# A change to a kernel

A Trainium2 kernel in Tile. Each change is traced through the code before it is run; then its result is given, and at the end why.

## The inputs

From the reference program:

~~~python
D_MODEL = 1024
BATCH = 1
SEQ = 1024
DEPTH = 1
MIX_WIDTH = D_MODEL
M_HEADS = 4
M_HEAD_DIM = (MIX_WIDTH // 2) // M_HEADS
M_WIDTH = M_HEADS * M_HEAD_DIM
CONV_WIDTH = 4
CHUNK = 64
D_HEADS = 4
D_HEAD_DIM = (MIX_WIDTH // 2) // (2 * D_HEADS)
D_WIDTH = D_HEADS * 2 * D_HEAD_DIM
Q_BLOCK = 128
P_HEADS = 8
N_KEYS = 128
N_EXPERTS = N_KEYS * N_KEYS
P_TOPK = 16
P_QUERY_DIM = 256
P_HALF = P_QUERY_DIM // 2
TOKEN_BLOCK = 128
EPS = 1e-6
NEG = -1e30
kernel_name = "hybrid_mlstm_diffattn_peer_block"
_drawn_inputs = setup_inputs
def setup_inputs(seed: int = 0) -> dict:
    key = jax.random.key(seed)
    ks = jax.random.split(key, 24)
    L, D = DEPTH, D_MODEL
    n_in = 4 * M_WIDTH + 2 * M_HEADS + 3 * D_WIDTH
    nrm = lambda k, shape, s: jax.random.normal(k, shape, jnp.float32) * s
    f_bias = jnp.linspace(3.0, 6.0, M_HEADS, dtype=jnp.float32)
    gate_b = jnp.concatenate([
        nrm(ks[7], (L, M_HEADS), 0.1),
        f_bias[None, :] + nrm(ks[8], (L, M_HEADS), 0.1)], axis=-1)
    return {
        "x": nrm(ks[0], (BATCH, SEQ, D), 1.0),
        "c": nrm(ks[1], (BATCH, D), 1.0),
        "ada_w": nrm(ks[2], (L, D, 6 * D), 0.5 * D ** -0.5),
        "ada_b": nrm(ks[3], (L, 6 * D), 0.02),
        "norm1_g": 1.0 + nrm(ks[4], (L, D), 0.02),
        "w_in": nrm(ks[5], (L, D, n_in), D ** -0.5),
        "conv_w": nrm(ks[6], (L, CONV_WIDTH, 2 * M_WIDTH), CONV_WIDTH ** -0.5),
        "conv_b": nrm(ks[9], (L, 2 * M_WIDTH), 0.02),
        "mlstm_gate_b": gate_b,
        "mlstm_norm_g": 1.0 + nrm(ks[10], (L, M_WIDTH), 0.02),
        "lambda_q1": nrm(ks[11], (L, D_HEAD_DIM), 0.1),
        "lambda_k1": nrm(ks[12], (L, D_HEAD_DIM), 0.1),
        "lambda_q2": nrm(ks[13], (L, D_HEAD_DIM), 0.1),
        "lambda_k2": nrm(ks[14], (L, D_HEAD_DIM), 0.1),
        "diff_norm_g": 1.0 + nrm(ks[15], (L, 2 * D_HEAD_DIM), 0.02),
        "w_out": nrm(ks[16], (L, MIX_WIDTH, D), MIX_WIDTH ** -0.5),
        "norm2_g": 1.0 + nrm(ks[17], (L, D), 0.02),
        "peer_w_query": nrm(ks[18], (L, D, P_HEADS * P_QUERY_DIM), D ** -0.5),
        "peer_sub_keys": nrm(ks[19], (L, P_HEADS, 2, N_KEYS, P_HALF), P_HALF ** -0.5),
        "peer_u": nrm(ks[20], (L, N_EXPERTS, D), D ** -0.5),
        "peer_v": nrm(ks[21], (L, N_EXPERTS, D), 0.1),
        "final_g": 1.0 + nrm(ks[22], (D,), 0.02),
    }
def setup_inputs(seed=0):
    import zlib
    import numpy as np
    out = dict(_drawn_inputs(seed))
    spreads = {}
    factors = {'ada_b': 3.179,
     'norm1_g': 8.0,
     'conv_b': 26.708,
     'mlstm_norm_g': 8.0,
     'lambda_q1': 3.076,
     'lambda_k1': 8.0,
     'lambda_q2': 8.0,
     'lambda_k2': 8.0,
     'diff_norm_g': 8.0,
     'norm2_g': 8.0,
     'peer_w_query': 3.554,
     'peer_sub_keys': 3.564,
     'peer_u': 3.933,
     'peer_v': 3.54,
     'final_g': 8.096}
    for name, (base, spread) in spreads.items():
        noise = np.random.default_rng([zlib.crc32(name.encode()), seed]).standard_normal(out[name].shape)
        drawn = base * np.exp(spread * noise) if base else spread * noise
        out[name] = __import__('jax').numpy.asarray(drawn.astype(out[name].dtype))
    for name, factor in factors.items():
        out[name] = (out[name] * factor).astype(out[name].dtype)
    return out
~~~

## The kernel

This version passes the check below. Parts that the changes do not touch are left out, as marked.

~~~python
import math
from contextlib import ExitStack, contextmanager
import concourse.bass as bass
import concourse.tile as tile
from concourse import mybir
from concourse._compat import with_exitstack
F32 = mybir.dt.float32
F32R = mybir.dt.float32r
F16 = mybir.dt.float16
BF16 = mybir.dt.bfloat16
I32 = mybir.dt.int32
U32 = mybir.dt.uint32
U16 = mybir.dt.uint16
AF = mybir.ActivationFunctionType
OP = mybir.AluOpType
AX = mybir.AxisListType.X
PSUM = bass.MemoryType.PSUM
DRAM = bass.MemoryType.DRAM
P = 128
T = 1024
D = 1024
NC = D // P
EPS = 1e-6
NEG = -1e30
HM = 4
HD = 4
PH = 8
TOPK = 16
LAM0 = 0.8 - 0.6 * math.exp(0.0)
ROWN = [TOPK // (i + 1) for i in range(TOPK)]
# ... lines 31 to 37 stand in the diff
PD = 300000
NBM = max(GROUPS)
def bcast(ap, n=P):
    return bass.AP(tensor=ap.tensor, offset=ap.offset, ap=[[0, n]] + [list(e) for e in ap.ap[1:]])
@with_exitstack
def kernel_body(ctx: ExitStack, tc: tile.TileContext, x, c_col, ada_w, ada_b, ada_bc, n1c,
# ... lines 44 to 56 stand in the diff
        by_tag.update({t: fl for t in ("sv", "si", "s2", "cand", "fv", "fp", "c2", "pos", "sf", "ds", "ii", "jj", "zz",
                                       "g", "ef", "t8")})
        def tile(self, shape, dtype, tag="", **kw):
            return self.by_tag.get(tag, fe).tile(shape, dtype, **({"tag": tag} if tag else {}), **kw)
    fr = Front()
    pv3 = pv.rearrange("(i j) d -> i j d", j=P)
    J, JG = 4, 8
# ... lines 64 to 71 stand in the diff
    nc.vector.tensor_scalar(ident, jp, 0.0, None, op0=OP.is_equal)
    identb = con.tile([P, P], BF16, name="identb")
    nc.vector.tensor_copy(identb, ident)
    mask_lt = con.tile([P, P], BF16, name="mask_lt")
    nc.vector.tensor_scalar(mask_lt, jp, 0.0, NEG, op0=OP.is_lt, op1=OP.mult)
    mask_gt = con.tile([P, P], BF16, name="mask_gt")
    nc.vector.tensor_scalar(mask_gt, jp, 0.0, NEG, op0=OP.is_gt, op1=OP.mult)
    ones = con.tile([P, P], F32, name="ones")
    nc.vector.memset(ones, 1.0)
    sel1 = ones[0:HM, :]
    nid4 = con.tile([HM, HM], F32, name="nid4")
    nc.vector.tensor_scalar(nid4, ident[0:HM, 0:HM], -1.0, None, op0=OP.mult)
# ... lines 84 to 93 left out
    cc = con.tile([P, NC], F32, name="cc")
    nc.sync.dma_start(cc, c_col)
    sc = con.tile([P, NC], F32, name="sc")
# ... lines 97 to 99 left out
    n1 = con.tile([P, NC], F32, name="n1")
    nc.sync.dma_start(n1, n1c)
    n2 = con.tile([P, NC], F32, name="n2")
# ... lines 103 to 117 left out
    lmb = fr.tile([P, 4, 64], F32, tag="t2", name="lmb", bufs=T2)
    for i, l in enumerate((lq1, lk1, lq2, lk2)):
        nc.sync.dma_start(lmb[:, i, :], bcast(l))
    lsum = con.tile([P, 2], F32, name="lsum")
    ljunk = fr.tile([P, 64], F32, tag="t2", name="ljunk", bufs=T2)
    for i in range(2):
        nc.vector.scalar_tensor_tensor(ljunk, lmb[:, 2 * i], 1.0, lmb[:, 2 * i + 1], op0=OP.mult,
                                       op1=OP.mult, accum_out=lsum[:, i:i + 1])
# ... lines 126 to 131 left out
    rows_d = {k: drm.tile([1, D], F32, name=f"row_{k}") for k in ("g1", "g2", "a2", "b2")}
    def mod_sum(g, out):
        tmp = fr.tile([P, 512], F32, tag="t2", name="mtmp", bufs=T2)
        for cb in range(NC):
            w = fr.tile([P, 512], F32, tag="wr", name="wmod", bufs=WB)
# ... lines 137 to 141 left out
            yield
        out.append(tmp)
    def mod_col(g, tmp):
        ps = gbank("ps_mod")
# ... lines 146 to 148 left out
    def mod_row(g, tmp, key, mulrow):
        ps = gbank("ps_modr")
        nc.tensor.matmul(ps[0:1], ones[:, 0:1], tmp, start=True, stop=True)
        r = fr.tile([1, 3, 512], F32, tag="t8", name="mrow", bufs=T8)
# ... lines 153 to 155 left out
        if mulrow is not None:
# ... lines 157 to 159 left out
    def row_tile(src, name):
        r = fr.tile([P, D], F32, tag="kv", name=name, bufs=KV)
# ... lines 162 to 164 left out
    A1 = con.tile([P, NC], F32, name="A1")
    B2 = modc[:, 24:32]
    A2 = con.tile([P, NC], F32, name="A2")
    def mod_first():
        for g in range(4):
            o = []
            for _ in mod_sum(g, o):
                pass
            mod_col(g, o[0])
        nc.vector.scalar_tensor_tensor(A1, modc[:, 8:16], 1.0, n1, op0=OP.add, op1=OP.mult)
    def mod_rest():
        for g in range(4, 12):
            o = []
            yield from mod_sum(g, o)
            if 6 <= g < 10:
# ... lines 180 to 186 stand in the diff
    hT_d = drm.tile([P, NC, NDB * P], F32, name="hT_d")
    x1_d = drm.tile([T, D], F32, name="x1_d")
    kd_d = drm.tile([HD, P, T], F32, name="kd_d")
    vd_d = drm.tile([T, 512], F32, name="vd_d")
    h2_d = drm.tile([T, D], F32, name="h2_d")
    Cst = fr.tile([P, HM, 129], F32, name="Cst")
    mst = con.tile([HM, 1], F32, name="mst")
    nc.vector.memset(mst, 0.0)
    hist = con.tile([P, 8, 3], F32, name="hist")
    nc.vector.memset(hist, 0.0)
    Rst = [fr.tile([P, P], F32, name=f"Rst{i}") for i in range(2)]
    for r in Rst:
# ... lines 199 to 206 left out
    def rms_rstd(src, n, name):
        ms = fr.tile([P, 1], F32, tag="ms", name="ms", bufs=4)
        junk = fr.tile([P, D], BF16, tag="t2", name="junk", bufs=T2)
        nc.scalar.activation(junk[:, :n], src, AF.Square, accum_out=ms)
        nc.vector.tensor_scalar(ms, ms, 1.0 / n, EPS, op0=OP.mult, op1=OP.add)
        sq = fr.tile([P, 1], F32, tag="sq", name="sq", bufs=4)
        r = fr.tile([P, 1], F32, tag="rstd", name=name, bufs=4)
        rsqrt(r, ms, sq)
        return r
    def split(hi, lo, full):
        nc.vector.tensor_copy(hi, full)
        nc.gpsimd.tensor_tensor(lo, full, hi, op=OP.subtract)
    def to_T(rows, nb, c, scale, bias, hT, spill=None):
        ps = bank("ps_tr")
# ... lines 221 to 234 stand in the diff
    def proj(wsrc, col, hT, nb, mode, evac):
        n = nb * P
        m = 4 if mode == "T" else nb
        acc = [bank("ps_pj") for _ in range(2)]
# ... lines 239 to 264 stand in the diff
        ig, z, u, e0 = (gs[i // 2][:, i % 2, :n] for i in range(4))
        nc.scalar.activation(ig, ps[0:HM, :n], AF.Identity, bias=gb[0:HM])
        nc.scalar.activation(z, ps[32:32 + HM, :n], AF.Identity, bias=gb[32:32 + HM])
        nc.scalar.activation(u, z, AF.Abs)
        nc.scalar.activation(e0, u, AF.Exp, scale=-1.0)
        nc.scalar.activation(u, e0, AF.Identity, bias=ones[0:HM, 0:1])
        nc.vector.scalar_tensor_tensor(e0, u, -1.0, e0, op0=OP.add, op1=OP.subtract)
        nc.scalar.activation(u, u, AF.Ln)
        nc.vector.scalar_tensor_tensor(z, z, 0.0, e0, op0=OP.min, op1=OP.add)
        nc.vector.tensor_sub(z, z, u)
        for b in range(nb):
            s = slice(b * P, (b + 1) * P)
# ... lines 277 to 280 left out
    def mlstm_chunk(first, b, a_, b_, qT, kT, v, mo, mix):
# ... lines 282 to 286 left out
        nc.vector.tensor_scalar(R[32:32 + HM], M, mst[:, 0:1], -1.0, op0=OP.subtract, op1=OP.mult)
        nc.vector.scalar_tensor_tensor(R[64:64 + HM], M, -1.0, b_[:, s], op0=OP.mult, op1=OP.subtract)
        nc.vector.tensor_scalar(R[96:96 + HM], a_[:, s], M[:, P - 1:P], None, op0=OP.subtract)
        nM = fr.tile([HM, HM, P], F32, tag="t2", name="nM", bufs=T2)
# ... lines 291 to 297 left out
        ps = bank("ps_R")
# ... lines 299 to 307 left out
        yield
# ... lines 309 to 312 left out
        Dw = fr.tile([P, 512], F32, tag="t2", name="Dw", bufs=T2)
        for h in range(HM):
            nc.scalar.activation(Dw[:, h * P:(h + 1) * P], pb[:, h * P:(h + 1) * P], AF.Exp, bias=acol[:, h:h + 1])
# ... lines 316 to 319 left out
        yield
        num = fr.tile([P, HM, 129], F32, tag="t2", name="num", bufs=T2)
        for hh in range(2):
# ... lines 323 to 328 left out
            else:
                p4 = bank("ps_qc")
                for j in range(2):
                    h = 2 * hh + j
                    nc.tensor.matmul(p4[:, j * 129:j * 129 + 129], qT[:, h, s], Cst[:, h, :], start=True, stop=True)
                    nc.scalar.activation(num[:, h], p4[:, j * 129:j * 129 + 129], AF.Copy, scale=inter[:, h:h + 1])
                nc.vector.tensor_add(num[:, 2 * hh:2 * hh + 2], p3[:, 0:258].rearrange("p (j e) -> p j e", j=2),
                                     num[:, 2 * hh:2 * hh + 2])
        yield
# ... lines 338 to 340 left out
        kw = fr.tile([P, 512], F32, tag="t2", name="kw", bufs=T2)
# ... lines 342 to 356 left out
        yield
# ... lines 358 to 362 left out
        hm = fr.tile([P, HM, P], F32, tag="t2", name="hm", bufs=T2)
        nc.vector.tensor_mul(hm, num[:, :, 0:128], dn[:, 1, :, None].to_broadcast([P, HM, P]))
        ms = fr.tile([P, HM], F32, tag="hms", name="hms", bufs=2)
        for h in range(HM):
            nc.vector.scalar_tensor_tensor(num[:, h, 0:128], hm[:, h], 1.0, hm[:, h], op0=OP.mult, op1=OP.mult,
                                           accum_out=ms[:, h:h + 1])
# ... lines 369 to 375 left out
    class Unit:
        pass
    def att_heads(t0, nb, dq, mix):
        ms = fr.tile([P, NBM, HD], F32, tag="ams", name="ams", bufs=1)
        units = []
        for h in range(HD):
            for b in range(nb):
                u = Unit()
                u.h, u.b, u.i, u.end = h, b, t0 + b, t0 + nb
                u.dq, u.mix, u.ms, u.first, u.units = dq, mix, ms, b == 0, units
                units.append(u)
        return units, ms
    def att_load(u):
        kT = fr.tile([P, T], F32, tag="kv", name="akT", bufs=KV)
        nc.sync.dma_start(kT[:, :u.end * P], kd_d[u.h, :, 0:u.end * P])
        vh = fr.tile([P, 8, P], F32, tag="kv", name="avh", bufs=KV)
# ... lines 392 to 395 left out
    def att_S(u):
# ... lines 397 to 402 left out
        e = fr.tile([P, 2, T], F32, tag="t8", name="ae", bufs=T8)
        st = fr.tile([P, 2, 8], F32, tag="ast", name="ast", bufs=3)
        for p in range(2):
            S = []
            for j, (s0, wd) in enumerate(parts):
                ps = bank("ps_S")
                last = j == npt - 1
                nc.tensor.matmul(ps[:, :wd], u.dq[p * 64:(p + 1) * 64, h, b * P:(b + 1) * P],
                                 kT[p * 64:(p + 1) * 64, s0:s0 + wd], start=True, stop=not last)
                if last:
                    nc.tensor.matmul(ps[:, wd - P:wd], identb, mask_gt, start=False, stop=True)
                nc.vector.tensor_reduce(st[:, p, j:j + 1], ps[:, :wd], axis=AX, op=OP.max)
                S.append(ps)
            if npt == 2:
                nc.vector.tensor_max(st[:, p, 0:1], st[:, p, 0:1], st[:, p, 1:2])
            nc.vector.tensor_scalar(st[:, p, 2:3], st[:, p, 0:1], -SCL, None, op0=OP.mult)
            for j, (s0, wd) in enumerate(parts):
                nc.scalar.activation(e[:, p, s0:s0 + wd], S[j][:, :wd], AF.Exp, scale=SCL, bias=st[:, p, 2:3],
                                     accum_out=st[:, p, 4 + j:5 + j])
        if npt == 2:
            nc.vector.tensor_add(st[:, :, 4], st[:, :, 4], st[:, :, 5])
        nc.vector.reciprocal(st[:, :, 6], st[:, :, 4])
        nc.vector.tensor_mul(st[:, 1, 7:8], st[:, 1, 6:7], nlam)
        nc.scalar.activation(e[:, 0, :w], e[:, 0, :w], AF.Copy, scale=st[:, 0, 6:7])
        nc.vector.scalar_tensor_tensor(e[:, 0, :w], e[:, 1, :w], st[:, 1, 7:8], e[:, 0, :w], op0=OP.mult, op1=OP.add)
        u.e = e
    def att_V(u):
        h, b, i, e = u.h, u.b, u.i, u.e
        po = bank("ps_o")
        for s0 in range(0, i + 1, 4):
# ... lines 433 to 436 left out
            aT = fr.tile([P, 512], F32, tag="t2", name="aT", bufs=T2)
            nc.scalar.activation(aT[:, :m * P], pt[:, :m * P], AF.Copy)
# ... lines 439 to 441 left out
        nc.scalar.activation(mv, po[:, :P], AF.Copy)
        junk = fr.tile([P, P], F32, tag="ajunk", name="ajunk", bufs=1)
        nc.vector.scalar_tensor_tensor(junk, mv, 1.0, mv, op0=OP.mult, op1=OP.mult, accum_out=u.ms[:, b, h:h + 1])
# ... lines 445 to 451 left out
    W8 = NBM * P
    class Group:
        pass
    def group(t0, nb):
        o = Group()
        o.t0, o.nb, o.n = t0, nb, nb * P
        o.tr = [slice((t0 + b) * P, (t0 + b + 1) * P) for b in range(nb)]
        return o
    def front_in(o):
        xn = [fr.tile([P, D], F32, tag="rows", name="xn", bufs=RB) for _ in range(o.nb)]
        for b in range(o.nb):
            nc.sync.dma_start(xn[b], x[o.tr[b], :])
            r = rms_rstd(xn[b], D, "r1")
# ... lines 465 to 475 stand in the diff
            o.dq[:, 2 * f:2 * f + 2, :n], pair(ps, n), AF.Copy))
        kst = fr.tile([P, HD, W8], F32, tag="c8", name="kst", bufs=C8)
        proj(w_in, 2568, o.hT, o.nb, "T", lambda f, ps: nc.scalar.activation(
            kst[:, 2 * f:2 * f + 2, :n], pair(ps, n), AF.Copy))
        nc.sync.dma_start(kd_d[:, :, t0 * P:t0 * P + n].rearrange("h p t -> p h t"), kst[:, :, :n])
    def front_proj(o):
        n, nb, t0 = o.n, o.nb, o.t0
        vst = fr.tile([P, NBM, 512], F32, tag="c8", name="vst", bufs=C8)
        proj(w_in, 3080, o.hT, nb, "R", lambda f, ps: nc.scalar.activation(vst[:, f], ps, AF.Copy))
        nc.sync.dma_start(vd_d[t0 * P:t0 * P + n, :].rearrange("(b p) e -> p b e", p=P), vst[:, :nb])
        o.a_, o.b_ = mlstm_rows(o.hT, nb)
        o.qk = []
        for which in range(2):
            pre = fr.tile([P, 4, 3 + W8], F32, tag="c4", name="pre", bufs=2)
            nc.vector.tensor_copy(pre[:, :, 0:3], hist[:, which * 4:which * 4 + 4])
            proj(w_in, which * 512, o.hT, nb, "T", lambda f, ps: nc.scalar.activation(
                pre[:, 2 * f:2 * f + 2, 3:3 + n], pair(ps, n), AF.Copy))
            nc.vector.tensor_copy(hist[:, which * 4:which * 4 + 4], pre[:, :, n:n + 3])
            q = fr.tile([P, HM, W8], F32, tag="c8", name="qk", bufs=C8)
            for f in range(4):
                g = which * 4 + f
                cv = fr.tile([P, W8], F32, tag="t2", name="cv", bufs=T2)
                nc.vector.tensor_scalar(cv[:, :n], pre[:, f, 0:n], cw[:, g, 0:1], None, op0=OP.mult)
                for i in range(1, 4):
                    nc.vector.scalar_tensor_tensor(cv[:, :n], pre[:, f, i:i + n], cw[:, g, i:i + 1], cv[:, :n],
                                                   op0=OP.mult, op1=OP.add)
                nc.scalar.activation(q[:, f, :n], cv[:, :n], AF.Silu, bias=cb_[:, g:g + 1])
            o.qk.append(q)
        o.v = fr.tile([P, NBM, HM, 129], F32, tag="c4", name="v", bufs=2)
        nc.vector.memset(o.v[:, :, :, 128:129], 1.0)
        proj(w_in, 1024, o.hT, nb, "R", lambda f, ps: nc.scalar.activation(
# ... lines 507 to 514 stand in the diff
        units, ams = att_heads(o.t0, nb, o.dq, o.mix)
        def rec():
            for b in range(nb):
                yield from mlstm_chunk(o.t0 + b == 0, b, o.a_, o.b_, o.qk[0], o.qk[1], o.v, o.mo, o.mix)
                yield
        steps = rec()
        att_S(units[0])
# ... lines 522 to 527 stand in the diff
                next(steps, None)
        for _ in steps:
            pass
# ... lines 531 to 537 stand in the diff
        o.x1 = x1
        for b in range(nb):
            nc.sync.dma_start(x1[b], x[o.tr[b], :])
        g1 = row_tile(rows_d["g1"], "g1r")
        def y_evac(half):
            def f_(f, ps):
                y = fr.tile([P, 512], F32, tag="t2", name="y", bufs=T2)
                sl = slice(half * 512, half * 512 + 512)
                nc.vector.tensor_mul(y, ps, g1[:, sl])
                nc.gpsimd.tensor_tensor(x1[f][:, sl], x1[f][:, sl], y, op=OP.add)
            return f_
        for half in range(2):
            proj(w_out, half * 512, mT, nb, "R", y_evac(half))
    def front_norm2(o):
        x1 = o.x1
        for b in range(o.nb):
# ... lines 554 to 560 stand in the diff
            to_T(x1, o.nb, c, A2[:, c:c + 1], B2[:, c:c + 1], o.h2T, spill)
        rows = [b for b in range(o.nb) if o.t0 + b not in DENSE]
        if rows:
            a2 = row_tile(rows_d["a2"], "a2r")
            b2 = row_tile(rows_d["b2"], "b2r")
            for b in rows:
                nc.vector.tensor_mul(x1[b], x1[b], a2)
                nc.vector.tensor_add(x1[b], x1[b], b2)
                nc.sync.dma_start(h2_d[o.tr[b], :], x1[b])
    def front_keys(o):
        n, nb = o.n, o.nb
        sv = [fr.tile([P, 16, TOPK], F32, tag="sv", name="sv", bufs=NBM) for _ in range(nb)]
        si = [fr.tile([P, 16, TOPK], U16, tag="si", name="si", bufs=NBM) for _ in range(nb)]
        for g in range(4):
            sk = fr.tile([P, 4, P], F32, tag="t2", name="sk", bufs=T2)
            nc.sync.dma_start(sk, skT[:, g * 4:g * 4 + 4, :])
            q = [fr.tile([P, 2, W8], F32, tag="t2", name="qp", bufs=T2) for _ in range(2)]
            proj(wq, g * 512, o.h2T, nb, "T", lambda f, ps: nc.scalar.activation(q[f][:, :, :n], pair(ps, n), AF.Copy))
            for b in range(nb):
# ... lines 580 to 583 left out
                s = fr.tile([P, 4, P], F32, tag="t2", name="s", bufs=T2)
                nc.scalar.activation(s, ps.rearrange("p (f n) -> p f n", f=4), AF.Copy)
# ... lines 586 to 589 left out
        return [route(sv[b], si[b], o.t0 + b in DENSE) for b in range(nb)]
# ... lines 591 to 596 left out
    def route(sv, si, dense):
# ... lines 598 to 610 left out
        KK = PH * TOPK
        pos = fr.tile([P, PH, TOPK], F16, tag="pos", name="pos", bufs=1)
# ... lines 613 to 618 left out
        nc.vector.tensor_tensor(ds[:, 0, :, 1:], sf[:, :, 1:], sf[:, :, :TOPK - 1], op=OP.subtract)
        tab = fr.tile([P, 2, PH, TOPK, TOPK], F16, tag="t8", name="tab", bufs=T8)
        big = fr.tile([P, 2, PH, TOPK, TOPK], F16, tag="t8", name="big", bufs=T8)
        for i in range(2):
            nc.scalar.activation(tab[:, i], ds[:, i, :, :, None].to_broadcast([P, PH, TOPK, TOPK]), AF.Copy)
        over = lambda c: c[:, None].to_broadcast([P, PH, TOPK, TOPK])
        each = lambda v: v[:, :, None, :].to_broadcast([P, PH, TOPK, TOPK])
        ge, pr = big[:, 0], big[:, 1]
        ii = fr.tile([P, 2, KK], F32, tag="ii", name="ii", bufs=2)
        iv = ii.rearrange("p two (h k) -> p two h k", h=PH)
# ... lines 629 to 633 left out
        nc.vector.tensor_tensor(ge, each(pos), over(startc), op=OP.is_ge)
        nc.vector.tensor_tensor(pr, ge, tab[:, 0], op=OP.mult)
        total(iv[:, 0])
        nc.vector.tensor_tensor(pr, ge, over(rown), op=OP.mult)
# ... lines 638 to 640 left out
        nc.vector.tensor_tensor(pr, pr, tab[:, 1], op=OP.mult)
        total(iv[:, 1])
        g = (fr if dense else gat).tile([P, PH, TOPK], F32, tag="g", name="g", bufs=2 if dense else 3)
        nc.vector.tensor_tensor(g, fv, fv[:, :, 0:1].to_broadcast([P, PH, TOPK]), op=OP.subtract)
        nc.scalar.activation(g, g, AF.Exp)
        zz = fr.tile([P, PH], F32, tag="zz", name="zz", bufs=2)
        nc.vector.tensor_reduce(zz, g, axis=AX, op=OP.add)
        nc.vector.reciprocal(zz, zz)
        nc.vector.tensor_tensor(g, g, zz[:, :, None].to_broadcast([P, PH, TOPK]), op=OP.mult)
        return ii, g
    SR = 2
    SL = 32 + 32 * SR
# ... lines 653 to 659 stand in the diff
        ei = gat.tile([P, P], I32, tag="ei", name="ei", bufs=3)
        nc.vector.tensor_copy(ei, ef)
        ps = (bank if tb >= T // P - GROUPS[-1] else gbank)("ps_ei")
        nc.tensor.transpose(ps[:, :P], ef, ident)
        eT = gat.tile([P, P], I32, tag="eT", name="eT", bufs=3)
        nc.vector.tensor_copy(eT, ps[:, :P])
        return ei, eT
    class Block:
        pass
    def g_start(tb, ei, eT, g):
        o = Block()
        o.tb, o.ei, o.eT, o.g = tb, ei, eT, g
        return o
    def g_u(o, k):
        if k == 0:
            o.h2 = gat.tile([P, D], F32, tag="grow", name="h2r", bufs=2)
            nc.sync.dma_start(o.h2, h2_d[o.tb * P:(o.tb + 1) * P, :])
            o.z = gat.tile([P, P], F32, tag="z", name="z", bufs=2)
# ... lines 678 to 684 stand in the diff
        nc.vector.tensor_mul(w, w, o.g.rearrange("p h k -> p (h k)"))
        o.acc = psg.tile([P, D], F32, tag="ga", name="ga")
        nc.tensor.transpose(o.acc[:, :P], w, ident)
        o.wT = gat.tile([P, 4, 32], F32, tag="wT", name="wT", bufs=2)
        nc.scalar.activation(o.wT, o.acc[:, :P].rearrange("p (q r) -> p q r", q=4), AF.Copy)
    def g_v(o, m):
        r, q = divmod(m, 4)
        t = q * 32 + r
# ... lines 693 to 705 stand in the diff
        nc.sync.dma_start(xo, x1_d[tr, :])
        g2 = gat.tile([P, D], F32, tag="grow", name="g2r", bufs=2)
        nc.sync.dma_start(g2, bcast(rows_d["g2"]))
        for hf in range(2):
            sl = slice(hf * 512, hf * 512 + 512)
            nc.vector.tensor_mul(g2[:, sl], accs[hf], g2[:, sl])
        nc.vector.tensor_add(xo, xo, g2)
        f = gat.tile([P, D], F32, tag="grow", name="fgr", bufs=2)
        ms = gat.tile([P, 1], F32, tag="gms", name="gms", bufs=2)
        nc.vector.scalar_tensor_tensor(f, xo, 1.0, xo, op0=OP.mult, op1=OP.mult, accum_out=ms)
        nc.vector.tensor_scalar(ms, ms, 1.0 / D, EPS, op0=OP.mult, op1=OP.add)
        nc.scalar.activation(ms, ms, AF.Sqrt)
        r = gat.tile([P, 1], F32, tag="grs", name="grs", bufs=2)
        nc.vector.reciprocal(r, ms)
# ... lines 720 to 738 stand in the diff
        gh = fr.tile([P, KK], F16, tag="gh", name="gh", bufs=1)
        gf = g.rearrange("p h k -> p (h k)")
        nc.vector.tensor_scalar(gh, gf, GSC, None, op0=OP.mult)
        nc.vector.tensor_copy(gs[:, 0], gh)
        nc.vector.scalar_tensor_tensor(gs[:, 1], gf, GSC, gs[:, 0], op0=OP.mult, op1=OP.subtract)
        ps = gbank("ps_gt")
        for i, src in enumerate((ii[:, 0], ii[:, 1], gs[:, 0], gs[:, 1])):
# ... lines 746 to 751 stand in the diff
                oh = fr.tile([P, 4, P, 4], F16, tag="oh", name="oh", bufs=OB)
                t0 = tg * TS + q * 4
# ... lines 754 to 766 stand in the diff
        hw = n // NH
        ah = hw // TS
        hT = de.tile([P, 2, NC, n], F32R, name="dhT")
        for c in range(NC):
            t = dn.tile([P, n], F32, tag="hld", name="hTld", bufs=HB)
            nc.sync.dma_start(t, hT_d[:, c, :])
            nc.scalar.activation(hT[:, 0, c], t, AF.Copy)
            nc.vector.tensor_sub(hT[:, 1, c], t, hT[:, 0, c])
        W = {}
        Gt = {}
        us = {}
        acc = []
        NJ = P // J
        def s_step(g, jj, hf):
            j = g * J + jj
            if j % JG == 0:
                Gt[hf] = de.tile([P, ah, JG, TS], F32, tag=f"G{hf}", name="Gt", bufs=1)
                nc.sync.dma_start(Gt[hf], G_d[hf * ah:(hf + 1) * ah, :, j:j + JG, :].rearrange("a p j t -> p a j t"))
            if hf == 0:
                u = dn.tile([P, NC, P], F32, tag="u", name="u", bufs=2)
                nc.sync.dma_start(u, puT[j])
                us[0] = de.tile([P, 2, NC, P], F32R, tag="us", name="us", bufs=2)
                nc.scalar.activation(us[0][:, 0], u, AF.Copy)
                nc.vector.tensor_sub(us[0][:, 1], u, us[0][:, 0])
                W[j] = dl.tile([P, 2, n], F32R, tag="W", name="W", bufs=6)
            u_ = us[0]
            sl = slice(hf * hw, (hf + 1) * hw)
            ps = gbank("ps_dS")[:, :hw]
            for c in range(NC):
                for i, (a, b) in enumerate(PASSES):
                    nc.tensor.matmul(ps, u_[:, a, c], hT[:, b, c, sl], start=c == 0 and i == 0, stop=c == NC - 1 and i == 2)
            ge = dn.tile([P, hw], F32, tag="ge", name="ge", bufs=2)
            nc.scalar.activation(ge, ps, AF.Gelu)
            gv = ge.rearrange("p (a t) -> p a t", t=TS)
# ... lines 801 to 807 stand in the diff
            v = dn.tile([P, 512], F32, tag="v", name="dv", bufs=3)
            nc.sync.dma_start(v, pv3[:, j, dh * 512:(dh + 1) * 512])
            vs = dn.tile([P, 2, 512], F32R, tag="vs", name="dvs", bufs=3)
            nc.scalar.activation(vs[:, 0], v, AF.Copy)
            nc.vector.tensor_sub(vs[:, 1], v, vs[:, 0])
            w = W[j]
            if not acc:
                acc.append(dl.tile([P, NDB, D], F32, name="dacc"))
            for tb in range(NDB):
                if jj == 0:
                    pacc[tb] = bank("ps_dA")
                for i, (a, b) in enumerate(PASSES):
                    nc.tensor.matmul(pacc[tb], w[:, a, tb * P:(tb + 1) * P], vs[:, b],
                                     start=jj == 0 and i == 0, stop=jj == J - 1 and i == 2)
                if jj == J - 1:
                    o = acc[0][:, tb, dh * 512:(dh + 1) * 512]
                    if g == 0:
                        nc.vector.tensor_copy(o, pacc[tb])
                    else:
                        nc.vector.tensor_add(o, o, pacc[tb])
        for jj in range(J):
            for hf in range(NH):
                s_step(0, jj, hf)
# ... lines 831 to 837 left out
        for b, tb in enumerate(DENSE):
            finish(tb, [acc[0][:, b, 0:512], acc[0][:, b, 512:1024]])
    @contextmanager
    def later(offset):
        tc.cur_priority += offset
        yield
        tc.cur_priority -= offset
    starts = [sum(GROUPS[:i]) for i in range(len(GROUPS))]
    gs = [group(t0, nb) for t0, nb in zip(starts, GROUPS)]
    front_in(gs[0])
    for k, o in enumerate(gs):
        front_proj(o)
        front_mix(o)
        front_out(o)
        if PIPE and k + 1 < len(gs):
# ... lines 853 to 872 stand in the diff
        dense(de, dm, dl)
_OUTS = [((1, 1024, 1024), 'float32')]
def _layouts(i):
    import numpy as np
    col = lambda a, n: np.ascontiguousarray(np.asarray(a).reshape(n, 128).T)
    g = lambda k: np.asarray(i[k])
    return [
        ("x", g("x")[0]),
        ("c", col(g("c"), 8)),
        ("ada_w", g("ada_w")[0]),
        ("ada_b", g("ada_b")),
# ... lines 884 to 905 left out
def kernel(**inputs):
# ... lines 907 to 909 left out
    from concourse import mybir as _mybir
    from concourse.bass_utils import run_bass_kernel_spmd as _run
    nc = _bacc.Bacc("TRN2", target_bir_lowering=False, num_devices=1)
    arrays, args = {}, []
    for name, a in _layouts(inputs):
        a = _np.ascontiguousarray(a)
        arrays[f"in_{name}_dram"] = a
        args.append(nc.dram_tensor(f"in_{name}_dram", a.shape, _mybir.dt.from_np(a.dtype), kind="ExternalInput").ap())
    outs = []
    for i, (shape, dtype) in enumerate(_OUTS):
        dt = _mybir.dt.from_np(_np.dtype(dtype))
        outs.append(nc.dram_tensor(f"out_{i}_dram", shape, dt, kind="ExternalOutput").ap())
# ... lines 922 to 925 left out
~~~

## The check

Each version is built for the chip and then run in the instruction-level simulator with its race detector on. The run must end, and the outputs must be finite and agree with the reference within bounds. A version can fail by a data race, a semaphore race, a deadlock, NaN or inf, wrong values, a read of memory that it has not written, or a refusal by the build. The simulator fills memory that was never written with NaN and refuses most reads of bytes that still belong to an earlier tile. Tile gives a tile its slot at its first write; tiles of one tag take their slots in the order in which the code first writes them, while other ready work may be reordered; a deadlock over slots is found when the kernel is built.

## Change 1, to the kernel above

~~~diff
--- before.py
+++ after.py
@@ -31,7 +31,7 @@
 ROWS = [sum(ROWN[:i]) for i in range(TOPK)]
 NCAND = sum(ROWN)
 GROUPS = [2, 2, 2, 2]
-DENSE = [1, 2, 3, 4, 5]
+DENSE = [2, 3, 4, 5]
 GSC = 2.0 ** 14
 PG = 100000
 PU = 200000
@@ -44,13 +44,15 @@
                              w_in, conv_w, conv_b, gate_b, mngc, lq1, lk1, lq2, lk2, dngc, w_out,
                              n2c, n2r, wq, skT, pu, puT, pv, fg, out, dbg=None):
     nc = tc.nc
+    WS, WB, T2, C8, KV, T8, WSPL, RB, SB, OB, PIPE, HB, WLO, PB, LAG = 3, 7, 7, 4, 2, 2, 4, 3, 1, 2, 0, 2, 0, 5, 2
+    RG, RP = 1.0, 0.7
     pool = lambda name, bufs, **k: ctx.enter_context(tc.tile_pool(name=name, bufs=bufs, **k))
     con = pool("con", 1)
     gat = pool("gat", 1)
     psg = pool("psg", 1, space=PSUM)
     drm = pool("drm", 1, space=DRAM)
     front_ctx = ctx.enter_context(ExitStack())
-    psb = pool("psb", 5, space=PSUM)
+    psb = pool("psb", PB, space=PSUM)
     fe, fm, ft, fl = (front_ctx.enter_context(tc.tile_pool(name=n, bufs=1)) for n in ("fe", "fm", "ft", "fl"))
     class Front:
         by_tag = {"wr": fm, "ws": fm, "mT": fm, "t2": ft}
@@ -64,8 +66,7 @@
     def bank(name):
         return psb.tile([P, 512], F32, tag="b", name=name)
     def gbank(name):
-        return psb.tile([P, 512], F32, tag="pg", name=name, bufs=1)
-    WS, WB, T2, C8, KV, T8, WSPL, RB, SB, OB, PIPE, HB = 3, 7, 7, 4, 2, 2, 4, 3, 2, 2, 0, 2
+        return psb.tile([P, 512], F32, tag="pg", name=name, bufs=6 - PB)
     jp = con.tile([P, P], I32, name="jp")
     nc.gpsimd.iota(jp, pattern=[[1, P]], base=0, channel_multiplier=-1)
     ident = con.tile([P, P], F32, name="ident")
@@ -180,7 +181,21 @@
                 mod_col(g, o[0])
             mod_row(g, o[0], {2: "g1", 3: "b2", 4: "a2", 5: "g2"}[g // 2], n2r if g // 2 == 4 else None)
         nc.vector.scalar_tensor_tensor(A2, modc[:, 32:40], 1.0, n2, op0=OP.add, op1=OP.mult)
-    background = [iter(())]
+    background = []
+    def tick():
+        for w in list(background):
+            w[2] += w[1]
+            while w[2] >= 1.0:
+                w[2] -= 1.0
+                if next(w[0], False) is False:
+                    background.remove(w)
+                    break
+    def drain(which):
+        for w in list(background):
+            if which is None or w[0] is which:
+                for _ in w[0]:
+                    pass
+                background.remove(w)
     NDB = len(DENSE)
     TS = 16
     G_d = drm.tile([NDB * P // TS, P, P, TS], F32, name="G_d")
@@ -221,14 +236,25 @@
         n = nb * P
         for b in range(nb):
             nc.tensor.transpose(ps[:, b * P:(b + 1) * P], rows[b][:, c * P:(c + 1) * P], ident)
-        nc.scalar.activation(hT[:, c, :n], ps[:, :n], AF.Identity, scale=scale, bias=bias)
-        if spill is not None and c % 4 == 3:
+        full = fr.tile([P, NBM * P], F32, tag="t2", name="full", bufs=T2)
+        nc.scalar.activation(full[:, :n], ps[:, :n], AF.Identity, scale=scale, bias=bias)
+        nc.scalar.activation(hT[:, 0, c, :n], ps[:, :n], AF.Identity, scale=scale, bias=bias)
+        nc.vector.tensor_sub(hT[:, 1, c, :n], full[:, :n], hT[:, 0, c, :n])
+        if spill is not None:
             to, lo, w = spill
-            nc.sync.dma_start(hT_d[:, c - 3:c + 1, to:to + w], hT[:, c - 3:c + 1, lo:lo + w])
+            nc.sync.dma_start(hT_d[:, c, to:to + w], full[:, lo:lo + w])
+    wcnt = [0]
     def wsplit(src):
         w = fr.tile([P, 512], F32, tag="wr", name="wr", bufs=WB)
         nc.sync.dma_start(w, src)
-        return w
+        ws = fr.tile([P, 2, 512], F32R, tag="ws", name="ws", bufs=WS)
+        nc.scalar.activation(ws[:, 0], w, AF.Copy)
+        wcnt[0] += 1
+        if wcnt[0] % WSPL == 0:
+            nc.vector.tensor_sub(ws[:, 1], w, ws[:, 0])
+        else:
+            nc.gpsimd.tensor_tensor(ws[:, 1], w, ws[:, 0], op=OP.subtract)
+        return ws
     def pair(ps, n):
         return ps[:, :2 * n].rearrange("p (f n) -> p f n", f=2)
     PASSES = ((0, 0), (1, 0), (0, 1))
@@ -239,26 +265,31 @@
         out = [acc[f // 2][:, f % 2 * n:f % 2 * n + n] for f in range(4)] if mode == "T" else acc
         for kb in range(NC):
             ws = wsplit(wsrc[kb * P:(kb + 1) * P, col:col + 512])
-            next(background[0], None)
+            tick()
             for f in range(m):
-                st, sp = kb == 0, kb == NC - 1
-                if mode == "T":
-                    st, sp = st and f % 2 == 0, sp and f % 2 == 1
-                    nc.tensor.matmul(out[f], ws[:, f * P:(f + 1) * P], hT[:, kb, :n], start=st, stop=sp)
-                else:
-                    nc.tensor.matmul(out[f], hT[:, kb, f * P:(f + 1) * P], ws, start=st, stop=sp)
+                for i, (a, b) in enumerate(PASSES):
+                    st, sp = kb == 0 and i == 0, kb == NC - 1 and i == 2
+                    if mode == "T":
+                        st, sp = st and f % 2 == 0, sp and f % 2 == 1
+                        nc.tensor.matmul(out[f], ws[:, a, f * P:(f + 1) * P], hT[:, b, kb, :n], start=st, stop=sp)
+                    else:
+                        nc.tensor.matmul(out[f], hT[:, b, kb, f * P:(f + 1) * P], ws[:, a], start=st, stop=sp)
         for f in range(2):
             evac(f, acc[f])
-    wg = fr.tile([P, NC, 40], F32, name="wg")
+    wg = fr.tile([P, NC, 40], F32, tag="t2", name="wg", bufs=T2)
     nc.vector.memset(wg, 0.0)
+    wgs = fr.tile([P, 2, NC, 40], F32R, name="wgs")
     with nc.allow_non_contiguous_dma(reason="eight gate columns"):
         nc.sync.dma_start(wg[:, :, 0:HM], w_in[:, 2048:2052].rearrange("(kb p) j -> p kb j", p=P))
         nc.sync.dma_start(wg[:, :, 32:32 + HM], w_in[:, 2052:2056].rearrange("(kb p) j -> p kb j", p=P))
+    split(wgs[:, 0], wgs[:, 1], wg)
     def mlstm_rows(hT, nb):
         n = nb * P
         ps = bank("ps_gate")
         for kb in range(NC):
-            nc.tensor.matmul(ps[0:40, :n], wg[:, kb], hT[:, kb, :n], start=kb == 0, stop=kb == NC - 1)
+            for i, (a, b) in enumerate(PASSES):
+                nc.tensor.matmul(ps[0:40, :n], wgs[:, a, kb], hT[:, b, kb, :n],
+                                 start=kb == 0 and i == 0, stop=kb == NC - 1 and i == 2)
         ab = fr.tile([HM, 2, NBM * P], F32, tag="gab", name="gab")
         gs = [fr.tile([HM, 2, NBM * P], F32, tag="t2", name="gs", bufs=T2) for _ in range(2)]
         a_, b_ = ab[:, 0, :n], ab[:, 1, :n]
@@ -465,11 +496,12 @@
             nc.vector.tensor_scalar(xn[b], xn[b], r, None, op0=OP.mult)
         if o.t0 == 0:
             mod_first()
-        o.hT = fr.tile([P, NC, W8], F32, tag="hT" if PIPE else "mT", name="hT")
+        o.hT = fr.tile([P, 2, NC, W8], F32R, tag="hT" if PIPE else "mT", name="hT")
         for c in range(NC):
             to_T(xn, o.nb, c, A1[:, c:c + 1], B1[:, c:c + 1], o.hT)
         if o.t0 == 0:
-            background[0] = mod_rest()
+            o.mod = mod_rest()
+            background.append([o.mod, 1.0, 0.0])
         n, t0 = o.n, o.t0
         o.dq = fr.tile([P, HD, W8], F32, tag="c8", name="dq", bufs=C8)
         proj(w_in, 2056, o.hT, o.nb, "T", lambda f, ps: nc.scalar.activation(
@@ -507,8 +539,8 @@
             o.v[:, f, :, 0:128], ps.rearrange("p (h e) -> p h e", h=HM), AF.Copy))
         o.mo = fr.tile([P, NBM, 512], F32, tag="c8", name="mo", bufs=C8)
         proj(w_in, 1536, o.hT, nb, "R", lambda f, ps: nc.scalar.activation(o.mo[:, f], ps, AF.Sigmoid))
-        for _ in background[0]:
-            pass
+        if t0 == 0:
+            drain(o.mod)
     def front_mix(o):
         nb = o.nb
         o.mix = [fr.tile([P, D], F32, tag="rows", name="mix", bufs=RB) for _ in range(nb)]
@@ -522,6 +554,8 @@
         for k in range(len(units)):
             if k + 1 < len(units):
                 att_S(units[k + 1])
+            for _ in range(3):
+                tick()
             next(steps, None)
             att_V(units[k])
             if k % 2:
@@ -531,7 +565,7 @@
         att_end(nb, o.mix, ams)
     def front_out(o):
         nb = o.nb
-        mT = fr.tile([P, NC, W8], F32, tag="mT", name="mT")
+        mT = fr.tile([P, 2, NC, W8], F32R, tag="mT", name="mT")
         for c in range(NC):
             to_T(o.mix, nb, c, mng[:, c:c + 1], 0.0, mT)
         x1 = [fr.tile([P, D], F32, tag="rows", name="x1", bufs=RB) for _ in range(nb)]
@@ -554,7 +588,7 @@
             nc.sync.dma_start(x1_d[o.tr[b], :], x1[b])
             r = rms_rstd(x1[b], D, "r2")
             nc.scalar.activation(x1[b], x1[b], AF.Copy, scale=r)
-        o.h2T = fr.tile([P, NC, W8], F32, tag="mT", name="h2T")
+        o.h2T = fr.tile([P, 2, NC, W8], F32R, tag="mT", name="h2T")
         ds = [b for b in range(o.nb) if o.t0 + b in DENSE]
         spill = (DENSE.index(o.t0 + ds[0]) * P, ds[0] * P, len(ds) * P) if ds else None
         for c in range(NC):
@@ -653,7 +687,7 @@
     strips = [gat.tile([P, 4, SL], F32, name=f"strip{q}") for q in range(2)]
     for q in range(2):
         nc.gpsimd.memset(strips[q], 0.0)
-    GB = 3
+    GB = 4
     def indices(ii, tb):
         ef = fr.tile([P, P], F32, tag="ef", name="ef", bufs=1)
         nc.vector.scalar_tensor_tensor(ef, ii[:, 0], 128.0, ii[:, 1], op0=OP.mult, op1=OP.add)
@@ -678,7 +712,12 @@
         u = gat.tile([P, D], F32, tag="gx", name="gu", bufs=GB)
         nc.gpsimd.indirect_dma_start(out=u, out_offset=None, in_=pu,
                                      in_offset=bass.IndirectOffsetOnAxis(ap=o.ei[:, k:k + 1], axis=0))
-        nc.vector.scalar_tensor_tensor(u, u, 1.0, o.h2, op0=OP.mult, op1=OP.mult, accum_out=o.z[:, k:k + 1])
+        def use():
+            nc.vector.scalar_tensor_tensor(u, u, 1.0, o.h2, op0=OP.mult, op1=OP.mult, accum_out=o.z[:, k:k + 1])
+            if k == P - 1:
+                g_w(o)
+                weighted.append(o)
+        return use
     def g_w(o):
         w = gat.tile([P, P], F32, tag="w", name="w", bufs=2)
         nc.scalar.activation(w, o.z, AF.Gelu)
@@ -693,13 +732,50 @@
         vt = gat.tile([P, D], F32, tag="gx", name="gv", bufs=GB)
         nc.gpsimd.indirect_dma_start(out=vt, out_offset=None, in_=pv,
                                      in_offset=bass.IndirectOffsetOnAxis(ap=o.eT[:, t:t + 1], axis=0))
-        st = strips[(r // SR) % 2]
-        i = r % SR
-        if i == 0 and q == 0:
-            nc.vector.tensor_copy(st[:, :, 31:31 + 32 * SR:32], o.wT[:, :, r:r + SR])
-        for hf in range(2):
-            nc.tensor.matmul(o.acc[q * 32:(q + 1) * 32, hf * 512:(hf + 1) * 512], st[:, q, 31 + 32 * i - r:63 + 32 * i - r],
-                             vt[:, hf * 512:(hf + 1) * 512], start=r == 0, stop=r == 31)
+        def use():
+            st = strips[(r // SR) % 2]
+            i = r % SR
+            if i == 0 and q == 0:
+                nc.vector.tensor_copy(st[:, :, 31:31 + 32 * SR:32], o.wT[:, :, r:r + SR])
+            for hf in range(2):
+                nc.tensor.matmul(o.acc[q * 32:(q + 1) * 32, hf * 512:(hf + 1) * 512],
+                                 st[:, q, 31 + 32 * i - r:63 + 32 * i - r],
+                                 vt[:, hf * 512:(hf + 1) * 512], start=r == 0, stop=r == 31)
+            if m == P - 1:
+                finish(o.tb, [o.acc[:, 0:512], o.acc[:, 512:1024]])
+        return use
+    waiting, weighted, pending = [], [], []
+    def gathers():
+        nu = nv = 0
+        ov = None
+        while True:
+            some = False
+            if ov is None and weighted:
+                ov, nv = weighted.pop(0), 0
+            if ov is not None:
+                pending.append(g_v(ov, nv))
+                some, nv = True, nv + 1
+                while len(pending) > LAG:
+                    pending.pop(0)()
+                if nv == P:
+                    ov = None
+                yield True
+            if waiting and len(weighted) + (ov is not None) < 2:
+                pending.append(g_u(waiting[0], nu))
+                some, nu = True, nu + 1
+                while len(pending) > LAG:
+                    pending.pop(0)()
+                if nu == P:
+                    waiting.pop(0)
+                    nu = 0
+                yield True
+            if not some:
+                if pending:
+                    pending.pop(0)()
+                elif ended:
+                    return
+                yield True
+    ended = []
     def finish(tb, accs):
         tr = slice(tb * P, (tb + 1) * P)
         xo = gat.tile([P, D], F32, tag="grow", name="xo", bufs=2)
@@ -720,19 +796,6 @@
         nc.sync.dma_start(f, bcast(fg))
         nc.vector.scalar_tensor_tensor(xo, xo, r, f, op0=OP.mult, op1=OP.mult)
         nc.sync.dma_start(out[tr, :], xo)
-    def gather_stream(blocks):
-        prev = None
-        for o in blocks + [None]:
-            for n in range(P):
-                if prev is not None:
-                    g_v(prev, n)
-                if o is not None:
-                    g_u(o, n)
-            if prev is not None:
-                finish(prev.tb, [prev.acc[:, 0:512], prev.acc[:, 512:1024]])
-            if o is not None:
-                g_w(o)
-            prev = o
     def gates(ii, g, db):
         KK = PH * TOPK
         gs = fr.tile([P, 2, KK], F32, tag="gs", name="gs", bufs=1)
@@ -746,6 +809,16 @@
             nc.tensor.transpose(ps[:, i * P:(i + 1) * P], src, ident)
         dT = fr.tile([P, 4, P], F16, tag="dT", name="dT", bufs=2)
         nc.scalar.activation(dT, ps.rearrange("p (i t) -> p i t", i=4), AF.Copy)
+        last = None
+        def close(oh, stg, tg, q):
+            pg = gbank("ps_g")
+            for r in range(4):
+                for i in (2, 3):
+                    nc.tensor.matmul(pg[:, r * P:(r + 1) * P], oh[:, 0, :, r], oh[:, i, :, r], start=i == 2, stop=i == 3)
+            nc.scalar.activation(stg[:, :, q * 4:q * 4 + 4].rearrange("p j t -> p t j"),
+                                 pg.rearrange("p (t j) -> p t j", t=4), AF.Copy)
+            if q == TS // 4 - 1:
+                nc.sync.dma_start(G_d[db * (P // TS) + tg], stg)
         for tg in range(P // TS):
             stg = fr.tile([P, P, TS], F32, tag="stg", name="stg", bufs=SB)
             for q in range(TS // 4):
@@ -754,13 +827,11 @@
                 cols = lambda i: dT[:, i:i + 2, None, t0:t0 + 4].to_broadcast([P, 2, P, 4])
                 nc.vector.tensor_tensor(oh[:, 0:2], iotah[:, None].to_broadcast([P, 2, P, 4]), cols(0), op=OP.is_equal)
                 nc.vector.tensor_tensor(oh[:, 2:4], oh[:, 1:2].to_broadcast([P, 2, P, 4]), cols(2), op=OP.mult)
-                pg = gbank("ps_g")
-                for r in range(4):
-                    for i in (2, 3):
-                        nc.tensor.matmul(pg[:, r * P:(r + 1) * P], oh[:, 0, :, r], oh[:, i, :, r], start=i == 2, stop=i == 3)
-                nc.scalar.activation(stg[:, :, q * 4:q * 4 + 4].rearrange("p j t -> p t j"),
-                                     pg.rearrange("p (t j) -> p t j", t=4), AF.Copy)
-            nc.sync.dma_start(G_d[db * (P // TS) + tg], stg)
+                if last is not None:
+                    close(*last)
+                last = (oh, stg, tg, q)
+                yield True
+        close(*last)
     def dense(de, dn, dl):
         n = NDB * P
         NH = 2
@@ -801,7 +872,7 @@
             nc.vector.scalar_tensor_tensor(gv, gv, 1.0 / GSC, Gt[hf][:, :, j % JG, :], op0=OP.mult, op1=OP.mult)
             w = W[j]
             nc.scalar.activation(w[:, 0, sl], ge, AF.Copy)
-            nc.gpsimd.tensor_tensor(w[:, 1, sl], ge, w[:, 0, sl], op=OP.subtract)
+            (nc.gpsimd if WLO else nc.vector).tensor_tensor(w[:, 1, sl], ge, w[:, 0, sl], op=OP.subtract)
         pacc = {}
         def v_step(g, dh, jj):
             j = g * J + jj
@@ -853,20 +924,24 @@
             front_in(gs[k + 1])
         front_norm2(o)
         rt = front_keys(o)
-        blocks = []
         for b, (ii, g) in enumerate(rt):
             if o.t0 + b in DENSE:
-                with later(PG):
-                    gates(ii, g, DENSE.index(o.t0 + b))
+                background.append([gates(ii, g, DENSE.index(o.t0 + b)), RP, 0.0])
             else:
                 ei, eT = indices(ii, o.t0 + b)
-                blocks.append(g_start(o.t0 + b, ei, eT, g))
-        if blocks:
-            with later(PU):
-                gather_stream(blocks)
+                waiting.append(g_start(o.t0 + b, ei, eT, g))
+        if k == 0:
+            stream = gathers()
+            background.append([stream, RG, 0.0])
         if not PIPE and k + 1 < len(gs):
             front_in(gs[k + 1])
+    for w in list(background):
+        if w[0] is not stream:
+            drain(w[0])
     front_ctx.close()
+    ended.append(True)
+    with later(PU):
+        drain(stream)
     with tc.tile_pool(name="de", bufs=1, reuse_waits="tile") as de, \
             tc.tile_pool(name="dm", bufs=1, reuse_waits="tile") as dm, \
             tc.tile_pool(name="dl", bufs=1, reuse_waits="tile") as dl, later(PD):
~~~

### Trace

**Step 1. Hunks in order.**
- `DENSE = [2, 3, 4, 5]`: groups 1 and 2 are dense, groups 0 and 3 gather; `NDB` = 4.
- The constants move up: `SB` 2 to 1, `PB` 5, `LAG` 2, `RG` 1.0, `RP` 0.7, `WLO` 0.
- `psb` has `PB` = 5 banks for tag `b`, and `pg` has `6 - PB` = 1.
- `background` becomes a list, with `tick` and `drain`.
- `to_T` writes a hi and lo pair in F32R through `full` (tag `t2`), and spills per `c`.
- `wsplit` returns `ws` [P, 2, 512] F32R; `proj` and `mlstm_rows` run three passes; `wg` moves to `t2` and `wgs` is new.
- `hT`, `mT` and `h2T` double.
- `front_proj` drains `o.mod`; `front_mix` ticks three times per unit.
- `GB` 4; `g_u` and `g_v` return deferred `use` closures; `gathers` replaces `gather_stream`.
- `gates` becomes a generator with a one-step lag (`close`).
- `W` low part moves to VectorE.
- The driver appends gates generators and one stream, then drains them.

**Step 2. The moved constants.** `PB` is used in `pool("psb", PB, ...)` and in `gbank`; both come after the new assignment. The pg count was 1 and stays 1. PSUM is 5 + 1 banks plus `ga` [P, 1024] fp32, which is 4 KiB or 2 banks: 8 banks, as the PSUM page gives. No bank is added.

**Step 3. `tick` and `drain`.** Is a generator dropped by accident? `mod_rest` yields None, and `None is False` does not hold, so only exhaustion removes it. `drain(o.mod)` matches by identity; an already removed entry is simply absent. `mod_rest` is therefore complete at the end of the first `front_proj`, before `A2` and `rows_d` are read in `front_norm2` and `front_out`. This closes.

**Step 4. The three-pass matmuls.** In mode T, `st` is true only for kb 0, pass 0, even f. With n = 256, f = 0 and 1 share a bank; f = 1 finds its bits cleared by f = 0's first matmul and overwrites. Between them f = 0's passes 1 and 2 set only columns 0..255. `sp` falls on the odd f's last pass. The columns are disjoint, the idiom that the Trainium skill's PSUM page gives. In mode R each f has its own bank. Writers of `ws[:, 0]` and `ws[:, 1]` precede the reads in code. GpSimd subtracts SBUF operands only. `hT[:, 1]` is written by VectorE from `full` and `hT[:, 0]`, both SBUF starting at partition 0. These are legal.

**Step 5. `wg` and `wgs`.** `memset` covers all of `wg`, the DMAs fill eight columns, and `split` writes both halves of `wgs`. Every byte read is written, and `wg` can give its `t2` slot back after `split`.

**Step 6. The gather stream.** Can `grow` (2 slots) block? `h2` of block 1 is held while its `g_u` steps run, and `finish` needs `xo` and `g2` together. Block 0 runs 128 u steps alone; the last use is lagged by 2, so block 1 has started by the time block 0 enters `weighted`. v of block 0 and u of block 1 then alternate, with u a few steps ahead. Thus u 127 of block 1 is used before v 127 of block 0, and `h2` of block 1 is finished before `finish(0)`. Blocks 6 and 7 repeat this, since only two blocks wait at a time. `pending` peaks at 3 entries against `GB` = 4 slots. Nothing fails here.

**Step 7. `gates` run as two generators.** At k = 1, the loop appends `[gates(...), RP, 0.0]` twice, for blocks 2 and 3. Call them A and B. Are they interleaved? `tick` walks all entries: the first tick gives each 0.7, the second gives each 1.4 and so one step of A, then one step of B. The following `front_in(gs[2])` runs two `proj` calls of 8 ticks each: 16 ticks, 11 steps for each generator. They alternate strictly.

**Step 8. Slots by hand.** Among the shared tags are `oh` with `OB` = 2, `stg` with `SB` = 1, and `pg` with 1 bank.
- A step 1: transposes, `dT`, then `oh` A0; no close.
- B step 1: the same, `oh` B0.
- A step 2: `oh` A1 is written, then `close(A0)`: pg A0 by matmul, ScalarE copies it to `stg` A. This is the first write of `stg` A, which takes the only slot.
- B step 2: `oh` B1, then `close(B0)`: pg B0 by matmul, ScalarE copy into `stg` B. This first write needs the one `stg` slot.
- A step 3: `oh` A2, then `close(A1)`: pg A1 needs the one `pg` bank.

`oh` A1 needs the slot of A0, whose readers come later in the code inside `close(A0)`. Is this alone a deadlock? Those matmuls need only `oh` A0 and a pg bank, and ready work may be reordered before the write, so it closes.

**Step 9. The `stg` and `pg` cycle.** When is `stg` A given back? Its last reader is `nc.sync.dma_start(G_d[...], stg)` under `if q == TS // 4 - 1`, that is q = 3 with TS = 16, in A's fifth step. That requires `close(A1)`, `close(A2)` and `close(A3)`, each with a fresh pg bank. First writes of one tag follow code order, so pg A1 comes after pg B0. pg B0 is released only after its copy into `stg` B. That copy waits for the slot of `stg` A, and `stg` A waits for pg A1. The chain is pg A1 → pg B0 → `stg` B → `stg` A → pg A1. Other users of `gbank` between them cannot break it, since order within the tag stands and there is one bank.

Would reordering help? Letting pg A1 pass pg B0 is what the tag order forbids. With one `stg` slot no schedule exists. The old code ran `gates` to its end per block, so two `stg` tiles were never open across generators.

**Step 10. Remaining places.** `ii` and dense `g` have 2 slots; the first steps read them early in the next group, before its `route`. `G_d` indices run to 4 × 8 rows = 32, equal to `NDB * P // TS`. W's low part on VectorE reads two SBUF tensors from partition 0. SBUF grows by the F32R pairs and shrinks by one 8 KiB `stg`; the total cannot be formed from the printed lines.

**Step 11. Weighing.** The cycle of step 9 holds on every schedule and needs only printed lines: `bufs=SB` with 1, one pg bank, and two generators alternated by `tick`. Running out of space is possible but not shown. The forecast is a slot deadlock found when the kernel is built.

Verdict before the run: it deadlocks (chance of passing: 5 in 100).

### Result

The version deadlocked.

~~~text
DeadlockException: Deadlock detected!
Tile ps_g_7151 (needed by I-7152, InstMatmult from kernel.py::817) is waiting for a slot of tag 'pg' of pool 'psb' (bufs=1); all of that tag's slots are held by ps_g_7092.
Tile stg_7050 (needed by I-7101, InstActivation from kernel.py::818) is waiting for a slot of tag 'stg' (without tag= or offset=, a tile's tag is its name) of pool 'fe' (bufs=1); all of that tag's slots are held by stg_7034.
Tile oh_7148 (needed by I-7149, InstTensorTensor from kernel.py::828) is waiting for a slot of tag 'oh' (without tag= or offset=, a tile's tag is its name) of pool 'fe' (bufs=2); all of that tag's slots are held by oh_7076, oh_7089.
Tile gs_11614 (needed by I-11617, InstTensorCopy from kernel.py::805) is waiting for a slot of tag 'gs' (without tag= or offset=, a tile's tag is its name) of pool 'fe' (bufs=1); all of that tag's slots are held by gs_11598.
Tile g2r_16130 (needed by I-16131, InstDMACopy from kernel.py::784) is waiting for a slot of tag 'grow' of pool 'gat' (bufs=2); all of that tag's slots are held by h2r_16113, xo_16128.
Tile ga_15841 (needed by I-15842, InstMatmult from kernel.py::726) is waiting for a slot of tag 'ga' (without tag= or offset=, a tile's tag is its name) of pool 'psg' (bufs=1); all of that tag's slots are held by ga_7018.
Tile tab_16062 (needed by I-16065, InstActivation from kernel.py::657) is waiting for a slot of tag 't8' of pool 'fl' (bufs=2); all of that tag's slots are held by big_15974, tab_15973.
Tile ii_15977 (needed by I-15984, InstTensorTensor from kernel.py::667) is waiting for a slot of tag 'ii' (without tag= or offset=, a tile's tag is its name) of pool 'fl' (bufs=2); all of that tag's slots are held by ii_11359, ii_11448.
Tile pos_16055 (needed by I-16056, InstTensorCopy from kernel.py::647) is waiting for a slot of tag 'pos' (without tag= or offset=, a tile's tag is its name) of pool 'fl' (bufs=1); all of that tag's slots are held by pos_15966.
[cut]
~~~

## Trying a fix

Step 9 found the ps_g_7151 and stg_7050 waits. The cut message also shows a second cycle, contrary to step 6. From group 0's end to group 3's routing, tick runs 16 + 128 + 128 + 112 = 384 times, exactly u of blocks 0 and 1 plus v of block 0. LAG leaves v 126 and 127 pending. The drain then issues block 6's h2r_16113 before finish(0), whose xo_16128 takes the other grow slot; g2r_16130 waits. ga_15841 waits for ga_7018, read in finish(0), and the unused v rows of block 1 stop block 6's gathers. A repair must run one gates generator at a time and finish a block before another h2r. Chaining and flushing keep SB and the grow slots, so neither adds SBUF.

~~~diff
--- before.py
+++ after.py
@@ -759,4 +759,6 @@
                     pending.pop(0)()
                 if nv == P:
+                    while pending:
+                        pending.pop(0)()
                     ov = None
                 yield True
@@ -925,10 +927,13 @@
         front_norm2(o)
         rt = front_keys(o)
+        todo = []
         for b, (ii, g) in enumerate(rt):
             if o.t0 + b in DENSE:
-                background.append([gates(ii, g, DENSE.index(o.t0 + b)), RP, 0.0])
+                todo.append(gates(ii, g, DENSE.index(o.t0 + b)))
             else:
                 ei, eT = indices(ii, o.t0 + b)
                 waiting.append(g_start(o.t0 + b, ei, eT, g))
+        if todo:
+            background.append([(s for part in todo for s in part), RP, 0.0])
         if k == 0:
             stream = gathers()
~~~

One chain leaves one open stg. Its 64 steps and exhaustion need 93 ticks at 0.7, fewer than the 128 before the next route, so ii and dense g are read in time. The flush puts finish(0) before block 6's h2r; later blocks keep u one step ahead of v, so their h2r is free too. The 384 count leaves no spare tick. The main remaining risk is the unknown SBUF total after the F32R growth. Chance of passing: 72 in 100.

The patched version passed the check.

The run confirms that the patch cures the faults for the check and that the space fits; it was not run on a chip. No run tested either hunk alone. "A repair must run one gates generator at a time and finish a block before another h2r" is too strong: by the slot rule a second `stg` slot would also break the first cycle, and a third `grow` slot the second. Neither was run. It gives up the two blocks' alternation. The new-block test in `gathers` still rests on the tick count: with one tick fewer, block 6's `h2` would again be opened before `finish(0)`.

## Why change 1 failed

The rule that decides both cycles is the slot rule: one tag's tiles are first written in code order, and a slot returns only after its tile's last use, read or write.

For the gates it comes from one background entry per dense block, stepped in turn by `tick`, against the single `stg` slot of `SB` = 1. Before the change `gates` ran whole for each block, with `SB` = 2, so one block's `stg` tiles were finished before the next block's began.

The second fault is the same rule at another place. A closing routine that needs two slots of a tag together waits while a longer-lived tile, opened earlier in the code, holds one of two. That wait ends unless the tile's own readers wait for the routine. Here they do, through the shared `gx` slots. Before the change, `gather_stream` ran `finish` for a block after all `g_u` steps of the block beside it and before any later `g_u(o, 0)`, so no `h2` tile still had readers to come at that point.

On a chip. The build stops while the instructions are being ordered, so no program exists and nothing reaches a chip.

The trace in hindsight. Step 9 decided the first cycle.

Step 6 is false where it says "Blocks 6 and 7 repeat this" and "Nothing fails here". The 384 ticks after group 0 are 128 u steps, 2 more, 126 pairs of v and u, then v 126 and v 127. Block 6 comes next, with block 0's last two uses still pending, so its `h2` is opened before `finish` of block 0. The patched version runs the pending uses when `nv` reaches `P`, so `finish` comes first.

Step 10 left the space total open, and its list of what grows leaves out the fourth `gx` slot of `GB` = 4, another 4 KiB. The patched version changes no tile's size or `bufs`, and it passed, so the space was enough.

To carry over. When a helper that ran whole becomes a generator stepped in turn with others like it, list every tile it holds across a `yield` and compare the number of open copies with `bufs`. For a stream with lagged uses, count the ticks to find which block's tiles are open when the closing routine asks for its own.
